# A change to a kernel

A Trainium2 kernel in raw Bass. Each change is traced through the code before it is run; then its result is given, and at the end why.

## The inputs

From the reference program:

~~~python
D_MODEL = 1024
BATCH = 1
SEQ = 128
DEPTH = 2
DEC_BATCH = 1
DEC_SEQ = 512
PAST_LEN = 128
GRID_W = 64
POOL_WINDOWS = (2, 4, 8, 16)
POOL_GROUPS = 4
POOL_GC = 128
POOL_WIDTH = POOL_GROUPS * POOL_GC
NA_HEADS = 8
NA_HEAD_DIM = 64
NA_WIDTH = NA_HEADS * NA_HEAD_DIM
NA_WIN_ROWS = 8
NA_WIN_COLS = 16
MLA_HEADS = 8
MLA_NOPE_DIM = 64
MLA_ROPE_DIM = 32
MLA_V_DIM = 64
MLA_QK_DIM = MLA_NOPE_DIM + MLA_ROPE_DIM
MLA_Q_LORA = 384
MLA_KV_LORA = 256
MLA_WIDTH = MLA_HEADS * MLA_V_DIM
N_BRANCHES = 3
BRANCH_WIDTH = 512
IN_SPLIT_SIZES = (POOL_WIDTH, NA_WIDTH, NA_WIDTH, NA_WIDTH, MLA_Q_LORA, MLA_KV_LORA, MLA_ROPE_DIM, N_BRANCHES * D_MODEL)
IN_COLS = POOL_WIDTH + 3 * NA_WIDTH + MLA_Q_LORA + MLA_KV_LORA + MLA_ROPE_DIM + N_BRANCHES * D_MODEL
N_GROUPS = 4
EXPERTS_PER_GROUP = 4
N_EXPERTS = N_GROUPS * EXPERTS_PER_GROUP
TOP_K = 2
EXPERT_FF = 256
ROPE_BASE = 10000.0
EPS = 1e-6
Q_BLOCK = 128
NEG_INF = -1e30
kernel_name = 'hybrid_diffusion_prefix_step'
~~~

The reference program's inputs, by name, type and shape:

~~~text
x_prompt: float32 [1, 128, 1024]
x_sample: float32 [1, 512, 1024]
cache_na_k: float32 [1, 2, 128, 8, 64]
cache_na_v: float32 [1, 2, 128, 8, 64]
cache_mla_ckv: float32 [1, 2, 128, 256]
cache_mla_kpe: float32 [1, 2, 128, 32]
c: float32 [1, 1024]
c_ctx: float32 [1024]
w_mod: float32 [2, 1024, 6144]
b_mod: float32 [2, 6144]
g_pre_mix: float32 [2, 1024]
g_post_mix: float32 [2, 1024]
g_pre_ffn: float32 [2, 1024]
g_post_ffn: float32 [2, 1024]
w_in: float32 [2, 1024, 5792]
w_pool: float32 [2, 4, 128, 128]
pool_scale: float32 [2, 512]
na_rpb: float32 [2, 8, 15, 31]
mla_q_norm: float32 [2, 384]
mla_w_uq: float32 [2, 384, 768]
mla_kv_norm: float32 [2, 256]
mla_w_ukv: float32 [2, 256, 1024]
w_branch: float32 [2, 3, 512, 1024]
w_out: float32 [2, 1024, 1024]
w_group_router: float32 [2, 1024, 4]
w_expert_router: float32 [2, 1024, 16]
w_exp_gate: float32 [2, 16, 1024, 256]
w_exp_up: float32 [2, 16, 1024, 256]
w_exp_down: float32 [2, 16, 256, 1024]
~~~

## The kernel

This version passes the check below. Parts that the changes do not touch are left out, as marked.

~~~python
import concourse.bass as bass
from concourse import mybir
from contextlib import ExitStack
from collections import namedtuple
F32 = mybir.dt.float32
F32R = mybir.dt.float32r
U32 = mybir.dt.uint32
ALU = mybir.AluOpType
ACT = mybir.ActivationFunctionType
AX_X = mybir.AxisListType.X
ds = bass.ds
P = 128
D = 1024
KD = D // P
N_CTX, N_LAT = 128, 512
T = N_CTX + N_LAT
TT = T // P
# ... lines 18 to 35 left out
MT, MW = 2, 256
EPS = 1e-6
NG, EG = 4, 4
NE = NG * EG
FF = 256
FT = FF // P
# ... lines 42 to 46 left out
BLOCK = P
NB = (2 * T + NE * (BLOCK - 1)) // BLOCK
# ... lines 49 to 53 left out
NUNIT = 6
UNIT = 2048
# ... lines 56 to 61 left out
BRANCHES = (1, 2, 0)
# ... lines 63 to 77 left out
def mods_of(L):
    return NMOD if L + 1 < DEPTH else N_OWN
# ... lines 80 to 146 left out
def bass_hybrid_step(nc, x0, k_cache_t, v_cache, ckv_cache_t, kpe_cache_t, c_t, mod_aux, w_mod, w_in, w_pool,
# ... lines 148 to 150 left out
    with ExitStack() as ctx:
        sems = []
        def sem(name):
            s = ctx.enter_context(nc.semaphore(name))
            sems.append(s)
            return s
        def sb(name, shape, dt=F32):
            return ctx.enter_context(nc.sbuf_tensor(name, shape, dt))
        def twins(name, n):
            with nc.sbuf_tensor(name + "_r", [P, n], F32R) as as_r:
                pass
            return sb(name, [P, n]), as_r
        ring, ring_r = twins("ring", NUNIT * UNIT)
        hT, hT_r = twins("hT", KD * T)
        ysT, ysT_r = twins("ysT", 2 * NM * T)
# ... lines 166 to 170 left out
        r1, r1_r = twins("r1", R1_W)
        PART = KD * 256
        mid, mid_r = twins("mid", 4 * PART)
# ... lines 174 to 182 left out
        ids = sb("ids", [P, 64], U32)
        def view(buf, at, n, **kw):
            v = buf[:, at:at + n]
            if kw:
                (name, size), = kw.items()
                v = v.rearrange(f"p ({name} z) -> p {name} z", **{name: size})
            return v
# ... lines 190 to 201 left out
        xt = view(r1, KD * T, TT * D, t=TT)
# ... lines 203 to 244 left out
        st_ml = view(r1, KEPT + 2 * T, MW)
# ... lines 246 to 248 left out
        st_in = view(r1, NQ_W + T_W, MW)
        aux = [aux_na] * N_NA + [aux_ml] * (N_IN - N_NA) + [view(extra, 0, 2 * MW), view(u_sb, 2 * D, 2 * MW)] * 3
# ... lines 251 to 261 stand in the diff
        gb2 = [view(r1, 4 * D, D), view(r1, 13 * D, D)]
        mix_squares = view(r1, 12 * D, D)
        picks = [view(ysT, 2 * t * D, 2 * D, a=2) if t < 2 else view(r1, (0, 2, 10)[t - 2] * D, 2 * D, a=2) for t in range(TT)]
        assert 10 * D >= 2 * KD * T and 12 * D + 4 * FF <= R1_W
# ... lines 266 to 273 left out
        ident, tri, ones = const("ident"), const("tri"), const("ones")
# ... lines 275 to 310 left out
        n_e, blocks, blk_end, blk_start = sm(NE), sm(NE), sm(NE), sm(NE)
        bexp, npair_f, halves = sm(NB), sm(1), sm(NB // 2)
# ... lines 313 to 319 stand in the diff
        opair = ctx.enter_context(nc.psum_tensor("opair", [P, 1024], F32))
        MID = 512 - T // 2
# ... lines 322 to 324 left out
        spare = 2 * T // BLOCK
        mod_rows = nc.dram_tensor("mod_rows", [2, MOD], F32).ap()
# ... lines 327 to 340 stand in the diff
        def layer_plan(L):
            jobs, chunks = plan_jobs(L), plan_chunks(L)
            own = [ctx.enter_context(nc.semaphore(f"{n}{L}")) for n in SIGNALS]
            many = [[ctx.enter_context(nc.semaphore(f"{n}{L}_{i}")) for i in range(k)]
                    for n, k in (("filled", NPAIR), ("freed", NPAIR), ("landed", NUNIT))]
            return Layer(*own, *many, jobs, {key: i % NPAIR for i, key in enumerate(jobs)},
                         {key: i // NPAIR + 1 for i, key in enumerate(jobs)}, chunks, *plan_ring(chunks))
        layers = [layer_plan(L) for L in range(DEPTH)]
        now = [layers[0]]
        aux_in = [sem(f"aux_in{i}") for i in range(2)]
        mod_row, experts_done = sem("mod_row"), sem("experts_done")
# ... lines 352 to 358 stand in the diff
        q_ready = sem("q_ready")
        c_shifted, c_exped, c_scaled = sem("c_shifted"), sem("c_exped"), sem("c_scaled")
        biased, exped, scaled, pv_done, o_freed = (sem(n) for n in ("biased", "exped", "scaled", "pv_done", "o_freed"))
        y_high_ready, y_parts_ready, b_high_ready, b_parts_ready, summed = (
            sem(n) for n in ("y_high_ready", "y_parts_ready", "b_high_ready", "b_parts_ready", "summed"))
        merged_high_ready, merged_parts_ready, out_high_ready, out_parts_ready = (
            sem(n) for n in ("merged_high_ready", "merged_parts_ready", "out_high_ready", "out_parts_ready"))
        merged, x2_in, gb_in, bc2_in = sem("merged"), sem("x2_in"), sem("gb_in"), sem("bc2_in")
        x2_new, h2_ready, h2_stored = sem("x2_new"), sem("h2_ready"), [sem(f"h2_stored{i}") for i in range(2)]
        routed_a, routed_b, chosen, slots_ready, marks_ready, blocks_ready = (
            sem(n) for n in ("routed_a", "routed_b", "chosen", "slots_ready", "marks_ready", "blocks_ready"))
# ... lines 370 to 376 stand in the diff
        yo_stored = [sem(f"yo_stored{i}") for i in range(2)]
        rows_zeroed = sem("rows_zeroed")
        halved, normed, added = sem("halved"), sem("normed"), sem("added")
        mixed, sq3, root3 = (sem(n) for n in ("mixed", "sq3", "root3"))
        assert [s.num for s in sems] == list(range(sems[0].num, sems[-1].num + 1))
# ... lines 382 to 385 left out
        def await_job(eng, key):
            eng.wait_ge(now[0].filled[now[0].pair_of[key]], now[0].use_of[key])
            return pair[now[0].pair_of[key]]
        def await_read(eng, key):
            eng.wait_ge(now[0].freed[now[0].pair_of[key]], now[0].use_of[key])
        def await_summed(eng, i):
            m, n = MERGE[i]
            done = sum(b == n for _, b in MERGE[:i + 1])
            if n == BRANCHES[0]:
                await_read(eng, ("branch", m, n))
# ... lines 396 to 433 left out
        block = ctx.enter_context(nc.Block())
        @block.sync
        def _(sp):
# ... lines 437 to 439 left out
            for i, j in enumerate(PRO):
                if i == 2:
                    for j2 in range(MT):
                        for a in range(2):
                            sp.dma_start(pro_aux[32 * j2:32 * j2 + 2, :, a * MW:(a + 1) * MW],
# ... lines 445 to 451 stand in the diff
                    if t < TT - 1:
                        sp.wait_ge(added, t + 1)
# ... lines 454 to 456 left out
            for L in range(DEPTH):
# ... lines 458 to 502 left out
                def store_mods(upto):
                    while stored[0] <= min(upto, N_OWN - 1):
# ... lines 505 to 507 left out
                        for i in range(MT):
                            at_ = j * 512 + i * MW
# ... lines 510 to 522 left out
                def load_key_cache():
# ... lines 524 to 526 left out
                    for b in (3, 6):
                        sp.dma_start(nkT[:, :, b * P:(b + 1) * P], k_cache_t[ds(L, 1)].rearrange("a (m p) t -> p (a m) t", p=P)).then_inc(now[0].caches_in, 16)
# ... lines 529 to 534 left out
                else:
# ... lines 536 to 540 left out
                    store_x()
                    load_small()
                    load_key_cache()
# ... lines 544 to 551 stand in the diff
                            sp.wait_ge(now[0].parts_ready, release[1] + 1)
                        else:
                            await_job(sp, release)
                        if before[0] == "mod":
# ... lines 556 to 561 left out
                    if key[0] == "mod":
# ... lines 563 to 575 left out
                        for i in range(MT):
                            sp.dma_start(aux[n][32 * i:32 * i + 2].rearrange("r (a n) -> r a n", a=2),
                                         mod_aux[ds(L + ahead, 1)][:, j:j + 1].rearrange("a b r (s i n) -> i (a b r) s n", s=2, i=MT)[i])\
# ... lines 579 to 600 stand in the diff
        def _(act):
            now[0] = layers[0]
            def token_root(t):
                nc.scalar.activation(squares, xt[:, t, :], ACT.Square, accum_out=ssx[:, t:t + 1]).then_inc(now[0].x_squared, 1)
                act.wait_ge(now[0].x_squared, t + 1)
                nc.scalar.activation(rsx[:, t:t + 1], ssx[:, t:t + 1], ACT.Sqrt, scale=1.0 / D, bias=eps).then_inc(now[0].x_root, 1)
            def tokens_evicted(t):
                ps = await_job(act, ("xt", t))
                if t == 0:
                    ins = nc.scalar.copy(h_high[:, 0, :], ps[:, :])
                else:
                    for out, part in zip(grid_rows(h_high, t), token_rows(ps[:, :].rearrange("p (k n) -> p k n", k=KD))):
                        ins = nc.scalar.copy(out, part)
                ins.then_inc(now[0].h_high_ready, 1)
                nc.scalar.copy(h_t[:, :, t * P:(t + 1) * P], ps[:, :].rearrange("p (k c) -> p k c", k=KD))\
                    .then_inc(now[0].freed[now[0].pair_of[("xt", t)]], 1)
            def split_high(i):
# ... lines 618 to 620 left out
                nc.scalar.copy(half_parts(i)[0], w).then_inc(now[0].high_ready, 1)
            act.wait_ge(cv_in, 16)
            nc.scalar.activation(cols[:, 0:2 * KD], cvraw, ACT.Silu).then_inc(cv_ready, 1)
# ... lines 624 to 629 left out
            for L in range(DEPTH):
                now[0] = layers[L]
# ... lines 632 to 641 stand in the diff
                    if g:
                        c, n = GROUPS[g - 1]
                        await_job(act, ("gate", 4 * c + 3, n))
                    nc.scalar.copy(branch_parts(g)[0], ring_view(ring, key, NM, 512)).then_inc(b_high_ready, 1)
                def branch_input_high(n):
                    for m in range(NM):
# ... lines 648 to 654 stand in the diff
                        if t == 2:
                            split_high(0)
# ... lines 657 to 659 left out
                for m in range(NM):
                    ps = await_job(act, ("nk", m))
                    nc.scalar.copy(nkT[:, m, 0:3 * P], ps[:, TMID:TMID + 3 * P])
                    nc.scalar.copy(nkT[:, m, 4 * P:6 * P], ps[:, TMID + 3 * P:TMID + T]).then_inc(now[0].freed[now[0].pair_of[("nk", m)]], 1)
                    if m % 2:
# ... lines 665 to 672 stand in the diff
                await_read(act, ("nv", 1, 0))
                act.dma_start(layer(o_nv).rearrange("a p n -> p (a n)"), nv[:, 0, :]).then_inc(caches_out, 16)
# ... lines 675 to 716 left out
                def neighbourhood():
                    for i in range(NU + LAG_PV):
# ... lines 719 to 727 left out
                        if i < NU:
                            w = na_width(na_units[i][1])
                            for a in range(2):
                                own = na_probs[i % 3][:, a * w:(a + 1) * w]
# ... lines 732 to 818 left out
                def root(count, dump, values):
                    c = slice(count - 1, count)
                    nc.scalar.activation(dump, values, ACT.Square, accum_out=ss[:, c]).then_inc(sq3, 1)
                    act.wait_ge(sq3, count)
# ... lines 823 to 836 left out
                nc.scalar.activation(e4, e4, ACT.Exp).then_inc(routed_b, 1)
                act.wait_ge(routed_a, 2)
# ... lines 839 to 860 stand in the diff
                for t in range(TT):
                    act.wait_ge(mixed, t + 1)
# ... lines 863 to 869 left out
                if not last_layer(L):
# ... lines 871 to 873 left out
                    act.sem_inc(layer_done, 1)
# ... lines 875 to 877 left out
        def _(dve):
# ... lines 879 to 881 left out
            def selectors():
                for g in range(2):
                    ins = V.tensor_copy(sel[0:2, g * P:(g + 1) * P], ident[0:2, g:g + 1].to_broadcast([2, P]))
# ... lines 885 to 888 left out
            for i, b in enumerate(PRO):
                dve.wait_ge(pro_filled, i + 1)
                for j in range(MT):
                    own = slice(32 * j, 32 * j + 2)
# ... lines 893 to 896 left out
                for j in range(MT):
                    own = slice(32 * j, 32 * j + 2)
# ... lines 899 to 910 left out
            def tokens_remainder(t):
                dve.wait_ge(now[0].h_high_ready, t + 1)
                await_read(dve, ("xt", t))
                for out, high, part in zip(grid_rows(h_low, t), grid_rows(h_high, t), token_rows(h_t[:, :, t * P:(t + 1) * P])):
                    ins = V.tensor_tensor(out, part, high, ALU.subtract)
# ... lines 916 to 921 left out
            for L in range(DEPTH):
                now[0] = layers[L]
                steps = [0]
                def link(ins):
                    ins.then_inc(dve_step, 1)
                    steps[0] += 1
                    dve.wait_ge(dve_step, steps[0])
                def mod_rows_of(n):
# ... lines 930 to 934 left out
                    for i in range(MT):
                        own = slice(32 * i, 32 * i + 2)
                        ins = V.scalar_tensor_tensor(out=modst[n][own], in0=ps[own, 0:MW], scalar=one, in1=aux[n][own, 0:MW],
# ... lines 938 to 940 left out
                    for i in range(MT):
                        own = slice(32 * i, 32 * i + 2)
# ... lines 943 to 978 left out
                def low_transposed(t):
                    ps = await_job(dve, ("lowt", t))
                    tok = slice(t * P, (t + 1) * P)
                    V.tensor_tensor(cqT[:, :, tok], ps[:, 0:QL].rearrange("p (k c) -> p k c", k=QT),
                                    lown[:, 0:QT].unsqueeze(2).to_broadcast([P, QT, P]), ALU.mult)
                    V.tensor_tensor(ckvT[:, :, tok], ps[:, QL:QL + KVL].rearrange("p (k c) -> p k c", k=KVT),
                                    lown[:, QT:QT + KVT].unsqueeze(2).to_broadcast([P, KVT, P]), ALU.mult)
# ... lines 986 to 993 stand in the diff
                    V.tensor_scalar(rs2[:, 2 * t:2 * t + 1], ss2[:, 2 * t:2 * t + 1], 1.0 / QL, EPS, ALU.mult, ALU.add)
                    V.tensor_scalar(rs2[:, 2 * t + 1:2 * t + 2], ss2[:, 2 * t + 1:2 * t + 2], 1.0 / KVL, EPS,
                                    ALU.mult, ALU.add).then_inc(low_ms, 1)
                    dve.wait_ge(low_root, t + 1)
                    link(V.reciprocal(rstd2[:, 2 * t:2 * t + 2], rs2[:, 2 * t:2 * t + 2]))
                    await_read(dve, ("low", t))
# ... lines 1000 to 1003 left out
                    if t:
# ... lines 1005 to 1011 left out
                        last = V.tensor_tensor(kp, kp, rot, ALU.add)
# ... lines 1013 to 1256 left out
                for t in range(TT):
                    last = V.scalar_tensor_tensor(out=slots[:, t, :], in0=blk_start, scalar=float(BLOCK),
# ... lines 1259 to 1265 left out
                link(V.tensor_tensor(reached, both.to_broadcast(n2), const("first").unsqueeze(1).to_broadcast(n2), ALU.is_ge))
# ... lines 1267 to 1271 left out
                for k in range(2):
                    half = in_block[:, k * TT:(k + 1) * TT, :]
                    ins = V.tensor_tensor(half, half, const("tok").unsqueeze(2).to_broadcast([P, TT, NB]), ALU.mult)
                ins.then_inc(marks_ready, 1)
                V.tensor_copy(slot_ids.unsqueeze(2), both).then_inc(slots_ready, 1)
                link(V.tensor_tensor(bcmp, blk_end.unsqueeze(1).to_broadcast([P, NB, NE]),
                                     const("blk").unsqueeze(2).to_broadcast([P, NB, NE]), ALU.is_le))
                link(V.tensor_reduce(bexp, bcmp, AX_X, ALU.add))
                link(V.tensor_scalar(bexp, bexp, float(NE - 1), None, ALU.min))
# ... lines 1281 to 1287 stand in the diff
                ps = await_job(dve, ("list", 0))
                V.tensor_copy(src_ids, ps[:, 0:NB]).then_inc(now[0].freed[now[0].pair_of[("list", 0)]], 1)
                dve.sem_inc(t_filled, 2)
                dve.sem_inc(h_filled, 2)
                dve.sem_inc(y_filled, 2)
                if not last_layer(L):
# ... lines 1294 to 1318 stand in the diff
                def mix(t):
                    a, b = picks[t][:, 0, :], picks[t][:, 1, :]
                    dve.wait_ge(picked[t], 32)
                    V.tensor_scalar(a, a, gate1[:, t, :], None, ALU.mult).then_inc(halved, 1)
                    dve.wait_ge(halved, t + 1)
                    V.scalar_tensor_tensor(out=a, in0=b, scalar=gate2[:, t, :], in1=a, op0=ALU.mult, op1=ALU.add)\
# ... lines 1325 to 1327 left out
                for t in range(TT):
# ... lines 1329 to 1332 left out
                    V.scalar_tensor_tensor(out=a, in0=a, scalar=unit, in1=gb2[min(t, 1)],
                                           op0=ALU.mult, op1=ALU.mult).then_inc(normed, 1)
                    dve.wait_ge(normed, t + 1)
                    V.tensor_tensor(x2[:, t, :], x2[:, t, :], a, ALU.add).then_inc(added if t < TT - 1 else x2_new, 1)
# ... lines 1337 to 1346 left out
        def _(pool):
            now[0] = layers[0]
            G = nc.gpsimd
            pool.wait_ge(consts_in, 16)
            pool.wait_ge(tables_in, 16 * ROWS)
            for L in range(DEPTH):
                now[0] = layers[L]
                steps = [0]
                def link(ins):
                    ins.then_inc(pool_step, 1)
                    steps[0] += 1
                    pool.wait_ge(pool_step, steps[0])
# ... lines 1359 to 1361 left out
                for t in range(TT - 2):
                    pool.wait_ge(now[0].h_high_ready, t + 1)
                    await_read(pool, ("xt", t))
                    if t == 0:
                        ins = G.tensor_tensor(h_low[:, 0, :].rearrange("p (k c) -> p k c", k=KD), h_t[:, :, 0:P],
                                              h_high[:, 0, :].rearrange("p (k c) -> p k c", k=KD), ALU.subtract)
                    else:
                        for out, high, part in zip(grid_rows(h_low, t), grid_rows(h_high, t), token_rows(h_t[:, :, t * P:(t + 1) * P])):
                            ins = G.tensor_tensor(out, part, high, ALU.subtract)
# ... lines 1371 to 1378 stand in the diff
                G.memset(tbr[:, :, 2 * WIN:3 * WIN], 0.0)
                G.tensor_tensor(tbr[:, :, 0:2 * WIN], tbr[:, :, 0:2 * WIN],
                                const("mask")[:, 0:2 * WIN].unsqueeze(1).to_broadcast([P, NH * ROWS, 2 * WIN]), ALU.add)\
                    .then_inc(bias_masked, 1)
                await_read(pool, ("u", NM - 1))
                edge = const("edge").rearrange("p (g a b) -> p g a b", g=NM, a=2)
                for g, w in enumerate(POOL_W):
# ... lines 1386 to 1392 left out
                    for i, (a, b) in enumerate(((C_AT, L_AT), (C_AT + N_CTX - 8, L_AT + N_LAT - 8))):
                        for c in (a, b):
                            ins = G.tensor_tensor(nxt[:, c:c + 8], nxt[:, c:c + 8], edge[:, g, i, :], ALU.mult)
# ... lines 1396 to 1409 left out
                n_pairs = pool.value_load(pair_count[0:1], min_val=1, max_val=NB // 2)
# ... lines 1411 to 1434 left out
        def _(pe):
# ... lines 1436 to 1439 left out
            def mm(out, lhsT, rhs, first, last):
                return nc.tensor.matmul(out, lhsT, rhs, start=first, stop=last, skip_group_check=True)
# ... lines 1442 to 1458 left out
            for L in range(DEPTH):
# ... lines 1460 to 1471 left out
                def three_products(out, w_parts, x_parts, first, last):
                    for j, (a, b) in enumerate(((0, 0), (0, 1), (1, 0))):
                        ins = mm(out, w_parts[a], x_parts[b], first and j == 0, last and j == 2)
                    return ins
# ... lines 1476 to 1506 left out
                for t in range(TT):
# ... lines 1508 to 1516 left out
                    last.then_inc(now[0].filled[now[0].pair_of[("xt", t)]], 1)
# ... lines 1518 to 1520 left out
                for a in range(2):
                    pe.wait_ge(now[0].parts_ready, 3 + a)
                    for t in range(TT):
                        ps = pair_for(pe, ("nv", a, t))
                        for k in range(KD):
                            last = three_products(ps[:, 0:256], [x[:, t, k * P:(k + 1) * P] for x in (h_high, h_low)],
# ... lines 1527 to 1529 left out
                    channels_split(("nq", m), 4 + m // 2, m % 2 * P, by_tile)
                for m in range(NM):
# ... lines 1532 to 1539 stand in the diff
                    tm = ltm[:, t % 2, :]
                    pieces = [(tm[:, k * P:(k + 1) * P], k * P) for k in range(QT + KVT)]
                    pieces.append((tm[:, QL + KVL - HD:LOW], QL + KVL))
# ... lines 1543 to 1569 left out
                def neighbourhood(n_mod):
                    heads = [slice(a * HD, (a + 1) * HD) for a in range(2)]
                    def scores(i):
# ... lines 1573 to 1575 left out
                        if t < TT - 2:
                            first, step = ((1, 1), (2, 2), (4, 1))[t]
                            at_ = (t + 1) * P
# ... lines 1579 to 1581 left out
                        else:
                            at_ = T - P
# ... lines 1584 to 1734 left out
                def count_chosen(_):
# ... lines 1736 to 1739 left out
                    mm(ps[:, 128:128 + TT * NE], ones, cf, True, True).then_inc(now[0].filled[now[0].pair_of[("cnt", 0)]], 1)
                def list_tokens(_):
# ... lines 1742 to 1745 left out
                    last.then_inc(now[0].filled[now[0].pair_of[("list", 0)]], 1)
                steps_of = {"list": list_tokens, "y": out_tile, "ht": tail_turn, "lg": tail_logits, "mod": modulate, "cnt": count_chosen}
                for kind, n in tail_of(L):
                    steps_of[kind](n)
                for key in now[0].jobs[-NPAIR:]:
# ... lines 1751 to 1802 stand in the diff
                    scale_rows()
                    pe.sem_inc(layer_done, 1)
def kernel(**inputs):
# ... lines 1806 to 1852 left out
    tiled = {
# ... lines 1854 to 1859 left out
        "first": np.tile(np.arange(NB + 1) * BLOCK, (P, 1)), "behind": np.tile(np.arange(P) - BLOCK, (P, 1)),
# ... lines 1861 to 1883 left out
~~~

## The check

Each version is built for the chip and then run in the instruction-level simulator with its race detector on. The run must end, and the outputs must be finite and agree with the reference within bounds. A version can fail by a data race, a semaphore race, a deadlock, NaN or inf, wrong values, a read of memory that it has not written, or a refusal by the build. The simulator fills memory that was never written with NaN and refuses most reads of bytes that still belong to an earlier tile.

## Change 1, to the kernel above

~~~diff
--- before.py
+++ after.py
@@ -251,11 +251,14 @@
         modst = [st_in] * N_NA + [st_ml] * (N_IN - N_NA) + [view(r1, tail, MW), view(r1, tail + MW, MW)]+ [view(r1, tail, MW), view(r1, tail + MW, MW)] * 2
         w13 = [view(ring, (1 - s) * 6144, 4096) for s in range(2)]
         w2s = [view(ring, (1 - s) * 6144 + 4096, 2048) for s in range(2)]
+        w13_parts = [(view(mid_r, s * 4096, 4096), view(ring_r, (1 - s) * 6144, 4096)) for s in range(2)]
+        w2_parts = [(view(ysT_r, s * 2048, 2048), view(ring_r, (1 - s) * 6144 + 4096, 2048)) for s in range(2)]
         pro_w = [view(ring, i * SLOT, SLOT, k=KD) for i in range(3)] + [view(hT, 0, SLOT, k=KD)]
         pro_aux = view(ysT, 0, 4 * 2 * MW, a=4)
         pro_st = view(mid, 0, 4 * MW, a=4)
         xg = view(r1, 0, 2 * D, a=2)
-        xgT = view(r1, 2 * D, 2 * D, a=2)
+        xg_parts = [(view(r1_r, (2 + s) * D, D), view(hT_r, s * D, D)) for s in range(2)]
+        hid_parts = [(view(hT_r, 2 * D + s * FF, FF), view(hT_r, 2 * D + (2 + s) * FF, FF)) for s in range(2)]
         yo = view(r1, 10 * D, 2 * D, a=2)
         sil = view(r1, 12 * D, 2 * FF, a=2)
         hid = view(r1, 12 * D + 2 * FF, 2 * FF, a=2)
@@ -313,7 +316,7 @@
         bcmp = view(pp, 0, NB * NE, a=NB)
         slot_ids = ids[:, 0:2 * TT]
         blk_ids = ids[:, 16:16 + NB]
-        pair_count = ids[:, 16 + NB:17 + NB]
+        pair_count, pairs_more = ids[:, 16 + NB:17 + NB], ids[:, 17 + NB:18 + NB]
         src_id = [ids[:, 60:61], ids[:, 61:62]]
         src_ids = sb("src_ids", [P, NB], U32)[:, :]
         pair = [ctx.enter_context(nc.psum_tensor(f"pair{i}", [P, 1024], F32)) for i in range(NPAIR)]
@@ -327,14 +330,14 @@
         h2_rows = nc.dram_tensor("h2_rows", [T, D], F32).ap()
         expert_out = nc.dram_tensor("expert_out", [NB * BLOCK, D], F32).ap()
         consts_in, cv_in, cv_ready, sel_ready = (ctx.enter_context(nc.semaphore(n)) for n in ("consts_in", "cv_in", "cv_ready", "sel_ready"))
-        x_loaded = [ctx.enter_context(nc.semaphore(f"x_loaded{t}")) for t in range(TT)]
+        x_loaded = [ctx.enter_context(nc.semaphore(f"x_loaded{i}")) for i in range(2)]
         x_stored = [ctx.enter_context(nc.semaphore(f"x_stored{i}")) for i in range(2)]
         pro_in = [ctx.enter_context(nc.semaphore(f"pro_in{i}")) for i in range(4)]
         pro_aux_in, pro_filled, pro_step, pro_rows = (
             ctx.enter_context(nc.semaphore(n)) for n in ("pro_aux_in", "pro_filled", "pro_step", "pro_rows"))
         tables_in = ctx.enter_context(nc.semaphore("tables_in"))
         layer_done = ctx.enter_context(nc.semaphore("layer_done"))
-        go = {e: ctx.enter_context(nc.semaphore("go_" + e)) for e in ("pe", "act", "dve", "pool")}
+        resumed = ctx.enter_context(nc.semaphore("resumed"))
         SIGNALS = ("x_squared", "x_root", "unit_ready", "scale_ready", "h_ready", "h_high_ready", "h_parts_ready",
                    "high_ready", "parts_ready", "small_in", "caches_in")
         Layer = namedtuple("Layer", SIGNALS + ("filled", "freed", "landed", "jobs", "pair_of", "use_of", "chunks", "unit_of", "fill_of", "released"))
@@ -352,7 +355,7 @@
         mod_stored = [sem(f"mod_stored{i}") for i in range(2)]
         bias_in, bias_masked = sem("bias_in"), sem("bias_masked")
         pooled, pool_step, kpe_copied = (sem(n) for n in ("pooled", "pool_step", "kpe_copied"))
-        dve_step, act_step = sem("dve_step"), sem("act_step")
+        dve_step = sem("dve_step")
         g_high_ready, g_parts_ready = sem("g_high_ready"), sem("g_parts_ready")
         low_sq, low_ms, low_root, low_scaled = sem("low_sq"), sem("low_ms"), sem("low_root"), sem("low_scaled")
         caches_out, kpe_out = sem("caches_out"), sem("kpe_out")
@@ -370,7 +373,10 @@
         id_ready, ran_on = sem("id_ready"), sem("ran_on")
         xg_in = [sem(f"xg_in{i}") for i in range(2)]
         picked = [sem(f"picked{i}") for i in range(TT)]
+        gate_in = [sem(f"gate_in{i}") for i in range(2)]
         up_in = [sem(f"up_in{i}") for i in range(2)]
+        rounded, w13_ready, w2_ready = sem("rounded"), sem("w13_ready"), sem("w2_ready")
+        hid_turned, down_ready = sem("hid_turned"), sem("down_ready")
         down_in = [sem(f"down_in{i}") for i in range(2)]
         t_filled, t_freed, h_filled, sil_ready, hid_ready, y_filled, y_read = (
             sem(n) for n in ("t_filled", "t_freed", "h_filled", "sil_ready", "hid_ready", "y_filled", "y_read"))
@@ -445,7 +451,7 @@
                                          mod_aux[0, 0:4, :, a * 512 + j2 * MW:a * 512 + (j2 + 1) * MW].rearrange("b r n -> r b n"))\
                                 .then_inc(pro_aux_in, 16)
                     for t in range(TT):
-                        sp.dma_start(xt[:, t, :], x0[t * P:(t + 1) * P, :]).then_inc(x_loaded[t], 16)
+                        sp.dma_start(xt[:, t, :], x0[t * P:(t + 1) * P, :]).then_inc(x_loaded[min(t, 1)], 16)
                 sp.dma_start(pro_w[i], w_mod[0, :, j * 512:(j + 1) * 512].rearrange("(k p) n -> p k n", p=P)).then_inc(pro_in[i], 16)
             def store_x():
                 for t in range(TT):
@@ -544,8 +550,7 @@
                     sp.wait_ge(layer_done, 4)
                     sp.sem_clear(range(sems[0].num, sems[-1].num + 1))
                     sp.sem_clear(layer_done)
-                    for e in ("pe", "act", "dve", "pool"):
-                        sp.sem_inc(go[e], 1)
+                    sp.sem_inc(resumed, 1)
                 for key, _, _, _ in now[0].chunks[3:]:
                     for before, release in now[0].released[key]:
                         if release[0] == "parts":
@@ -579,22 +584,36 @@
                                 .then_inc(aux_in[n % 2], 16)
                 store_mods(N_OWN - 1)
                 sp.wait_ge(blocks_ready, 1)
-                n_pairs = sp.value_load(pair_count[0:1], min_val=1, max_val=NB // 2)
+                n_more = sp.value_load(pairs_more[0:1], min_val=1, max_val=NB // 2 - 2)
                 await_job(sp, ("mod", N_OWN - 1 if last_layer(L) else NMOD - 2))
-                with sp.Fori(0, n_pairs) as it:
-                    for s in range(2):
-                        if s:
-                            await_job(sp, ("mod", mods_of(L) - 1))
-                        e = sp.value_load(blk_ids[0:1, ds(it * 2 + s, 1)], min_val=0, max_val=NE - 1)
-                        sp.wait_ge(h_filled, it * 2 + (s + 1))
-                        for w, at_ in ((w_gate, 0), (w_up, 2048)):
-                            sp.dma_start(w13[s][:, at_:at_ + 2048].rearrange("p (k f) -> p k f", k=KD),
-                                         w[ds(L * NE + e, 1)].rearrange("a (k p) f -> p (a k) f", p=P)).then_inc(up_in[s], 16)
-                        sp.wait_ge(y_filled, it * 2 + (s + 1))
-                        sp.dma_start(w2s[s].rearrange("p (k f) -> p k f", k=FT),
-                                     w_down[ds(L * NE + e, 1)].rearrange("a (k p) f -> p (a k) f", p=P)).then_inc(down_in[s], 16)
+                def expert_of(b):
+                    return sp.value_load(blk_ids[0:1, ds(b, 1)], min_val=0, max_val=NE - 1)
+                def load_up(b, s):
+                    e = expert_of(b)
+                    sp.wait_ge(h_filled, b + 1)
+                    for w, at_, signal in ((w_gate, 0, gate_in), (w_up, 2048, up_in)):
+                        sp.dma_start(w13[s][:, at_:at_ + 2048].rearrange("p (k f) -> p k f", k=KD),
+                                     w[ds(L * NE + e, 1)].rearrange("a (k p) f -> p (a k) f", p=P)).then_inc(signal[s], 16)
+                def load_down(b, s):
+                    e = expert_of(b)
+                    sp.wait_ge(y_filled, b + 1)
+                    sp.dma_start(w2s[s].rearrange("p (k f) -> p k f", k=FT),
+                                 w_down[ds(L * NE + e, 1)].rearrange("a (k p) f -> p (a k) f", p=P)).then_inc(down_in[s], 16)
+                load_up(0, 0)
+                await_job(sp, ("mod", mods_of(L) - 1))
+                load_up(1, 1)
+                load_down(0, 0)
+                def load_pair(b):
+                    load_up(b + 2, 0)
+                    load_down(b + 1, 1)
+                    load_up(b + 3, 1)
+                    load_down(b + 2, 0)
+                with sp.Fori(0, n_more) as it:
+                    load_pair(it * 2)
+                load_pair(n_more * 2)
+                load_down(n_more * 2 + 3, 1)
                 if not last_layer(L):
-                    sp.wait_ge(h_filled, n_pairs * 2 + 2)
+                    sp.wait_ge(h_filled, n_more * 2 + 6)
             store_x()
             await_x_stored(sp, DEPTH)
         @block.scalar
@@ -632,10 +651,6 @@
                 def layer(t):
                     return t[ds(L, 1)]
                 steps = [0]
-                def chain(ins):
-                    ins.then_inc(act_step, 1)
-                    steps[0] += 1
-                    act.wait_ge(act_step, steps[0])
                 def branch_high(g):
                     key = ("branch", *GROUPS[g])
                     await_landed(act, key)
@@ -648,7 +663,8 @@
                         nc.scalar.copy(y_high[n][:, m, :], yT[n][:, m, :]).then_inc(y_high_ready, 1)
                 if L == 0:
                     for t in range(TT):
-                        act.wait_ge(x_loaded[t], 16)
+                        if t < 2:
+                            act.wait_ge(x_loaded[t], 16 * (TT - 1) if t else 16)
                         token_root(t)
                     for t in range(TT):
                         tokens_evicted(t)
@@ -665,8 +681,8 @@
                         split_high(2 + m // 2)
                 await_read(act, ("nk", NM - 1))
                 if L:
-                    act.wait_ge(go["act"], 1)
-                    act.sem_clear(go["act"])
+                    act.wait_ge(resumed, 1)
+                    act.sem_inc(ran_on, 1)
                 act.dma_start(layer(o_nk_t).rearrange("a (m p) t -> p (a m) t", p=P), nkT[:, :, 0:N_CTX]).then_inc(caches_out, 16)
                 split_high(4)
                 split_high(5)
@@ -839,22 +855,58 @@
                 nc.scalar.activation(m2, m2, ACT.Exp).then_inc(routed_b, 1)
                 if L == 0:
                     act.wait_ge(rows_zeroed, 16 * (NB - spare))
-                act.sem_inc(sil_ready, 1)
                 act.sem_inc(y_read, 3)
                 for s in range(2):
                     act.sem_inc(yo_stored[s], 16)
                 out_blocks = expert_out.rearrange("(b p) d -> b p d", p=P)
+                await_read(act, ("list", 0))
                 act.wait_ge(blocks_ready, 1)
-                n_pairs = act.value_load(pair_count[0:1], min_val=1, max_val=NB // 2)
-                with act.Fori(0, n_pairs) as it:
+                n_more = act.value_load(pairs_more[0:1], min_val=1, max_val=NB // 2 - 2)
+                def round_up(s, rnd):
+                    for i, signal in enumerate((gate_in, up_in)):
+                        act.wait_ge(signal[s], rnd * 16 + 16)
+                        nc.scalar.copy(w13_parts[s][0][:, i * 2048:(i + 1) * 2048], w13[s][:, i * 2048:(i + 1) * 2048]).then_inc(rounded, 1)
+                def round_down(s, rnd):
+                    act.wait_ge(down_in[s], rnd * 16 + 16)
+                    nc.scalar.copy(w2_parts[s][0], w2s[s]).then_inc(rounded, 1)
+                def round_tokens(b, s):
+                    act.wait_ge(t_filled, b + 3)
+                    nc.scalar.copy(xg_parts[s][0], pair[0][:, :]).then_inc(rounded, 1)
+                def gate_values(b, s):
+                    act.wait_ge(h_filled, b + 3)
+                    nc.scalar.activation(sil[:, s, :], pair[1][:, s * 512:s * 512 + FF], ACT.Silu).then_inc(sil_ready, 1)
+                def round_hidden(b, s):
+                    act.wait_ge(hid_turned, b + 1)
+                    nc.scalar.copy(hid_parts[s][0], pair[1][:, s * 512:s * 512 + FF]).then_inc(rounded, 1)
+                def store_block(b, s, rnd):
+                    act.wait_ge(y_filled, b + 3)
+                    act.wait_ge(yo_stored[s], rnd * 16 + 16)
+                    nc.scalar.copy(yo[:, s, :], (pair[2], opair)[s][:, :]).then_inc(y_read, 1)
+                    act.wait_ge(y_read, b + 4)
+                    act.dma_start(out_blocks[ds(b, 1)].rearrange("a p d -> p (a d)"), yo[:, s, :]).then_inc(yo_stored[s], 16)
+                for i in range(2):
+                    act.wait_ge(h2_stored[i], 16 * ((TT + 1 - i) // 2))
+                round_up(0, 0)
+                round_tokens(0, 0)
+                round_up(1, 0)
+                def block_rounds(b, s, rnd, first, last):
+                    gate_values(b, s)
+                    if not (last and s):
+                        round_tokens(b + 1, 1 - s)
+                    round_down(s, rnd)
+                    round_hidden(b, s)
+                    if not (first and s == 0):
+                        store_block(b - 1, 1 - s, rnd - 1 + s)
+                    if not last:
+                        round_up(s, rnd + 1)
+                for s in range(2):
+                    block_rounds(s, s, 0, True, False)
+                with act.Fori(0, n_more) as it:
                     for s in range(2):
-                        act.wait_ge(h_filled, it * 2 + (s + 3))
-                        nc.scalar.activation(sil[:, s, :], pair[1][:, s * 512:s * 512 + FF], ACT.Silu).then_inc(sil_ready, 1)
-                        act.wait_ge(y_filled, it * 2 + (s + 3))
-                        act.wait_ge(yo_stored[s], it * 16 + 16)
-                        nc.scalar.copy(yo[:, s, :], (pair[2], opair)[s][:, :]).then_inc(y_read, 1)
-                        act.wait_ge(y_read, it * 2 + (s + 4))
-                        act.dma_start(out_blocks[ds(it * 2 + s, 1)].rearrange("a p d -> p (a d)"), yo[:, s, :]).then_inc(yo_stored[s], 16)
+                        block_rounds(it * 2 + (2 + s), s, it + 1, False, False)
+                for s in range(2):
+                    block_rounds(n_more * 2 + (2 + s), s, n_more + 1, False, True)
+                store_block(n_more * 2 + 3, 1, n_more + 1)
                 if not last_layer(L):
                     now[0] = layers[L + 1]
                     split_high(0)
@@ -986,8 +1038,8 @@
                     V.tensor_copy(kpeT[HD:QKD, tok], ps[HD:QKD, QL + KVL:QL + KVL + P])\
                         .then_inc(now[0].freed[now[0].pair_of[("lowt", t)]], 1)
                 if L:
-                    dve.wait_ge(go["dve"], 1)
-                    dve.sem_clear(go["dve"])
+                    dve.wait_ge(resumed, 1)
+                    dve.sem_inc(ran_on, 1)
                 dve.wait_ge(now[0].small_in, 80)
                 for t in range(TT):
                     dve.wait_ge(low_sq, t + 1)
@@ -1281,7 +1333,9 @@
                 V.tensor_copy(blk_ids, bexp)
                 link(V.tensor_scalar(halves, const("blk")[:, 0:NB:2], blk_end[:, NE - 1:NE], None, ALU.is_lt))
                 link(V.tensor_reduce(npair_f, halves, AX_X, ALU.add))
-                V.tensor_copy(pair_count, npair_f).then_inc(blocks_ready, 1)
+                V.tensor_copy(pair_count, npair_f)
+                link(V.tensor_scalar(npair_f, npair_f, -2.0, None, ALU.add))
+                V.tensor_copy(pairs_more, npair_f).then_inc(blocks_ready, 1)
                 if not last_layer(L):
                     mod_rows_of(N_IN + 3)
                     mod_rows_of(N_IN + 4)
@@ -1294,25 +1348,44 @@
                     mod_rows_of(N_IN + 5)
                     selectors()
                 dve.sem_inc(t_freed, 1)
-                dve.sem_inc(hid_ready, 3)
-                def transposed(b, s):
-                    dve.wait_ge(t_filled, b + 3)
-                    V.tensor_copy(xgT[:, s, :], pair[0][:, :]).then_inc(t_freed, 1)
+                dve.sem_inc(down_ready, 2)
+                def remainder_up(s, count):
+                    for i in range(2):
+                        own = slice(i * 2048, (i + 1) * 2048)
+                        dve.wait_ge(rounded, count + i)
+                        V.tensor_tensor(w13_parts[s][1][:, own], w13[s][:, own], w13_parts[s][0][:, own], ALU.subtract).then_inc(w13_ready, 1)
+                def remainder_down(s, count):
+                    dve.wait_ge(rounded, count)
+                    V.tensor_tensor(w2_parts[s][1], w2s[s], w2_parts[s][0], ALU.subtract).then_inc(w2_ready, 1)
+                def remainder_tokens(s, count):
+                    dve.wait_ge(rounded, count)
+                    V.tensor_tensor(xg_parts[s][1], pair[0][:, :], xg_parts[s][0], ALU.subtract).then_inc(t_freed, 1)
                 def hidden(b, s):
-                    dve.wait_ge(sil_ready, b + 2)
-                    V.tensor_tensor(hid[:, s, :], sil[:, s, :], pair[1][:, s * 512 + FF:s * 512 + 2 * FF], ALU.mult)\
-                        .then_inc(hid_ready, 1)
+                    dve.wait_ge(sil_ready, b + 1)
+                    V.tensor_tensor(hid[:, s, :], sil[:, s, :], pair[1][:, s * 512 + FF:s * 512 + 2 * FF], ALU.mult).then_inc(hid_ready, 1)
+                def remainder_hidden(s, count):
+                    dve.wait_ge(rounded, count)
+                    V.tensor_tensor(hid_parts[s][1], pair[1][:, s * 512:s * 512 + FF], hid_parts[s][0], ALU.subtract).then_inc(down_ready, 1)
                 dve.wait_ge(blocks_ready, 1)
-                n_pairs = dve.value_load(pair_count[0:1], min_val=2, max_val=NB // 2)
-                transposed(0, 0)
-                with dve.Fori(0, n_pairs - 1) as it:
-                    hidden(it * 2, 0)
-                    transposed(it * 2 + 1, 1)
-                    hidden(it * 2 + 1, 1)
-                    transposed(it * 2 + 2, 0)
-                hidden(n_pairs * 2 - 2, 0)
-                transposed(n_pairs * 2 - 1, 1)
-                hidden(n_pairs * 2 - 1, 1)
+                n_more = dve.value_load(pairs_more[0:1], min_val=1, max_val=NB // 2 - 2)
+                remainder_up(0, 1)
+                remainder_tokens(0, 3)
+                remainder_up(1, 4)
+                def block_remainders(b, s, last):
+                    hidden(b, s)
+                    if not (last and s):
+                        remainder_tokens(1 - s, b * 5 + 6)
+                    remainder_down(s, b * 5 + (4 if last and s else 7))
+                    remainder_hidden(s, b * 5 + (5 if last and s else 8))
+                    if not last:
+                        remainder_up(s, b * 5 + 9)
+                for s in range(2):
+                    block_remainders(s, s, False)
+                with dve.Fori(0, n_more) as it:
+                    for s in range(2):
+                        block_remainders(it * 2 + (2 + s), s, False)
+                for s in range(2):
+                    block_remainders(n_more * 2 + (2 + s), s, True)
                 if not last_layer(L):
                     now[0] = layers[L + 1]
                     split_low(0)
@@ -1371,8 +1444,8 @@
                     ins.then_inc(now[0].h_parts_ready, 1)
                 if L:
                     pool.sem_inc(layer_done, 1)
-                    pool.wait_ge(go["pool"], 1)
-                    pool.sem_clear(go["pool"])
+                    pool.wait_ge(resumed, 1)
+                    pool.sem_inc(ran_on, 1)
                 pool.wait_ge(bias_in, 16 * ROWS)
                 tbr = r1[:, NQ_W:NQ_W + T_W].rearrange("p (r c) -> p r c", c=GW)
                 link(G.tensor_copy(tbr[:, :, 3 * WIN:GW], tbr[:, :, WIN // 2:WIN // 2 + WIN]))
@@ -1532,8 +1605,8 @@
                     channels_split(("u", m), 6 + m // 2, m % 2 * P, by_tile)
                 await_read(pe, ("xt", TT - 1))
                 if L:
-                    pe.wait_ge(go["pe"], 1)
-                    pe.sem_clear(go["pe"])
+                    pe.wait_ge(resumed, 1)
+                    pe.sem_inc(ran_on, 1)
                 wa, wb = chunk(("low", 0), KD, LOW // 2), chunk(("low", 1), KD, LOW // 2)
                 def low_transposes(t):
                     pe.wait_ge(low_scaled, t + 1)
@@ -1751,52 +1824,57 @@
                     await_read(pe, key)
                 pe.wait_ge(slots_ready, 1)
                 pe.wait_ge(blocks_ready, 1)
-                n_pairs = pe.value_load(pair_count[0:1], min_val=2, max_val=NB // 2)
+                n_more = pe.value_load(pairs_more[0:1], min_val=1, max_val=NB // 2 - 2)
                 def gathered(b, s, rnd):
                     pe.wait_ge(xg_in[s], rnd * 16 + 16)
                     pe.wait_ge(t_freed, b + 1)
                     for k in range(KD):
                         last = nc.tensor.transpose(pair[0][:, k * P:(k + 1) * P], xg[:, s, k * P:(k + 1) * P], ident)
                     last.then_inc(t_filled, 1)
-                def up(b, s, rnd):
-                    pe.wait_ge(up_in[s], rnd * 32 + 32)
+                def up(b, s):
                     pe.wait_ge(t_freed, b + 2)
-                    pe.wait_ge(hid_ready, b + 2)
-                    for j in range(2 * FT):
-                        w = w13[s][:, (j // FT) * 2048:(j // FT + 1) * 2048].rearrange("p (k f) -> p k f", k=KD)
-                        for k in range(KD):
-                            last = mm(pair[1][:, s * 512 + j * P:s * 512 + (j + 1) * P],
-                                      w[:, k, (j % FT) * P:(j % FT + 1) * P], xgT[:, s, k * P:(k + 1) * P],
-                                      k == 0, k == KD - 1)
+                    pe.wait_ge(down_ready, b + 1)
+                    pe.wait_ge(w13_ready, b * 2 + 2)
+                    w = [x.rearrange("p (j k f) -> p k j f", j=2, k=KD) for x in w13_parts[s]]
+                    for k in range(KD):
+                        last = three_products(pair[1][:, s * 512:(s + 1) * 512], [x[:, k * P:(k + 1) * P] for x in xg_parts[s]],
+                                              [x[:, k] for x in w], k == 0, k == KD - 1)
                     last.then_inc(h_filled, 1)
-                def down(b, s, rnd):
-                    pe.wait_ge(down_in[s], rnd * 16 + 16)
-                    pe.wait_ge(hid_ready, b + 4)
+                def turn_hidden(b, s):
+                    pe.wait_ge(hid_ready, b + 1)
+                    for k in range(FT):
+                        last = nc.tensor.transpose(pair[1][:, s * 512 + k * P:s * 512 + (k + 1) * P], hid[:, s, k * P:(k + 1) * P], ident)
+                    last.then_inc(hid_turned, 1)
+                def down(b, s):
+                    pe.wait_ge(w2_ready, b + 1)
+                    pe.wait_ge(down_ready, b + 3)
                     pe.wait_ge(y_read, b + 2)
                     out = (pair[2], opair)[s]
                     for j in range(2):
                         for k in range(FT):
-                            last = mm(out[:, j * 512:(j + 1) * 512], hid[:, s, k * P:(k + 1) * P],
-                                      w2s[s][:, k * D + j * 512:k * D + (j + 1) * 512], k == 0, k == FT - 1)
+                            last = three_products(out[:, j * 512:(j + 1) * 512], [x[:, k * P:(k + 1) * P] for x in hid_parts[s]],
+                                                  [x[:, k * D + j * 512:k * D + (j + 1) * 512] for x in w2_parts[s]], k == 0, k == FT - 1)
                     last.then_inc(y_filled, 1)
+                def block(b, s, rnd, first, last):
+                    up(b, s)
+                    if not (last and s):
+                        gathered(b + 1, 1 - s, rnd + s)
+                    if not (first and s == 0):
+                        down(b - 1, 1 - s)
+                    turn_hidden(b, s)
                 gathered(0, 0, 0)
-                with pe.Fori(0, n_pairs - 1) as it:
-                    up(it * 2, 0, it)
-                    gathered(it * 2 + 1, 1, it)
-                    down(it * 2, 0, it)
-                    up(it * 2 + 1, 1, it)
-                    gathered(it * 2 + 2, 0, it + 1)
-                    down(it * 2 + 1, 1, it)
-                rnd = n_pairs - 1
-                up(n_pairs * 2 - 2, 0, rnd)
-                gathered(n_pairs * 2 - 1, 1, rnd)
-                down(n_pairs * 2 - 2, 0, rnd)
-                up(n_pairs * 2 - 1, 1, rnd)
-                down(n_pairs * 2 - 1, 1, rnd)
-                pe.wait_ge(y_filled, n_pairs * 2 + 2)
+                for s in range(2):
+                    block(s, s, 0, True, False)
+                with pe.Fori(0, n_more) as it:
+                    for s in range(2):
+                        block(it * 2 + (2 + s), s, it + 1, False, False)
+                for s in range(2):
+                    block(n_more * 2 + (2 + s), s, n_more + 1, False, True)
+                down(n_more * 2 + 3, 1)
+                pe.wait_ge(y_filled, n_more * 2 + 6)
                 if not last_layer(L):
                     pe.sem_inc(experts_done, 1)
-                    pe.wait_ge(y_read, n_pairs * 2 + 3)
+                    pe.wait_ge(y_read, n_more * 2 + 7)
                     pe.wait_ge(mod_row, MT * NMOD)
                     pe.wait_ge(sel_ready, 2)
                     now[0] = layers[L + 1]
~~~

### Trace

1. The hunks in diff order.
- Views: w13_parts (high in mid, low in ring), w2_parts (high in ysT, low in ring), xg_parts (high r1 2D..4D, low hT 0..2D) and hid_parts (hT 2D..3D); xgT goes.
- ids gains the column pairs_more.
- x_loaded shrinks to 2 semaphores. `go` becomes one `resumed`. act_step and `chain` go.
- New semaphores: gate_in, rounded, w13_ready, w2_ready, hid_turned, down_ready.
- SP: expert loads run ahead, with one pair peeled before the loop and one after.
- ACT: roundings, gate, store. DVE: pairs_more and remainders. Pool: `resumed`. PE: three-product up and down, and a transpose of hidden.

2. Extents. mid is 4*2048 = 8192 columns and w13_parts high uses 2*4096 = 8192. ysT is 2*NM*T = 5120 with NM 4, and w2 high uses 4096. hT is 5120; it uses 2048 + 4*256 = 3072. The low halves sit on w13 and w2s in ring at the same offsets. NB by the printed formula is 25, while `const("blk")[:, 0:NB:2]` into NB//2 cells needs an even NB; lines 49 to 53 are left out. At 25 or 26, 17+NB is 42 or 43, below src_id at 60.

3. pairs_more bounds. There are at least 1280/128 = 10 blocks, so 5 pairs and n_more >= 3. The maximum, NB//2 - 2, agrees with the subtraction. npair_f is read by the pair_count copy, then rewritten by the next DVE op, which is linked before the pairs_more copy. blocks_ready is on that last op of the same strict-FIFO engine, so both ids are covered.

4. x_loaded[1] receives four DMAs, 64. ACT waits 16 at t=0 and 16*4 = 64 at t=1, the full total, so the sharing leaves no ambiguous wait. Any other reader is in left-out lines.

5. Resume. SP waits layer_done 4, clears the sems range, clears layer_done, then increments `resumed`, which was created outside that range. L=1 is the only resume, so value 1 never needs clearing. ran_on is inside the range and incremented only after `resumed`. Could a left-out wait count ran_on? No printed line waits on it; this stays open. Semaphores: 8 added, 8 removed.

6. SP loads. h_filled starts at 2, and up(b) makes it b+3. load_up(b) waits b+1, so up(b-2) is done. y_filled works the same way. Order: up0, up1, down0, up2, down1, up3, down2. With n_more=3 the loop loads ups 2 to 7, the tail ups 8 and 9, then down 9. Blocks are 2*(3+2) = 10, as required. The final wait 2*3+6 = 12 equals 2+10. Each gate, up and down DMA has its own semaphore per slot, and the next use of a slot follows PE's read, so the 16-per-round waits are sound.

7. `rounded`. ACT: up(0) gives 1,2; tokens 3; up(1) 4,5; block 0 tokens 6, down 7, hidden 8, up 9,10; block 1 11, 12, 13, 14-15. DVE waits b*5+6, 7, 8, 9 and +1: equal. Last pair, b=8: tokens 46, down 47, hidden 48, no up. b=9: down 49 = 45+4, hidden 50 = 45+5. These match the special cases.

8. Weight and token hazards. DVE overwrites ring in place only after ACT copied it (`rounded`), element for element. ACT overwrites mid only after the new gate/up DMA, which follows up(b-2); that up had waited for w13_ready, so DVE's reads are over too. w13_ready: 2 per block, and up(b) waits 2b+2. w2 has the same chain. round_tokens(b+1) writes xg_parts[1-s], last read by up(b-1); it waits t_filled b+4, set by a transpose after up(b), and the Trainium skill's page on TensorE states that matmuls complete in order. t_freed: initial 1; gathered(b) waits b+1, up(b) waits b+2, both right.

9. pair[1], bank s. up writes all 512 columns. ACT reads the gate, sil_ready b+1; DVE multiplies by columns 256..511, hid_ready b+1; then PE transposes into 0..255, hid_turned b+1; ACT copies; DVE subtracts, down_ready b+3. Each engine waits for the previous one, so does any pair touch one bank at once? up(b+1) uses the other bank, and up(b+2) waits down_ready b+3, which is remainder_hidden(b). The Trainium skill's PSUM page makes same-bank access an error even for reads against reads; here ACT and DVE are strung by `rounded` and sil_ready. pair[0] is strung likewise by t_filled, rounded and t_freed.

10. Removed starting values. sil_ready lost its 1, and hidden waits b+1 instead of b+2. hid_ready lost its 3, and turn_hidden waits b+1. down_ready starts at 2: up(0) waits 1, up(1) 2, up(2) 3 = remainder_hidden(0). Correct.

11. sil, hid and hid_parts reuse. gate(b) follows ACT's hid_turned wait for b-2, after hidden(b-2). hidden(b) follows `rounded` for hidden b-2, after its transpose. round_hidden(b) follows store_block(b-2), which waited y_filled for down(b-2). Closed.

12. Output. y_read starts at 3, store(b) makes it b+4, and down(b) waits b+2, i.e. store(b-2). yo_stored rounds: store(0,0,0), store(1,1,0) from b=2 rnd 1, final store(9,1,4) waits 80 = 16 + 4*16. PE's closing waits: y_filled 12, y_read 13 = 9+4. Good.

13. Cycles. ACT block b: gate needs up(b); tokens needs gathered(b+1), t_freed b+2 already given; round_down(b) needs load_down(b), behind load_up(b+1), behind up(b-1); round_hidden needs turn(b), behind down(b-1), whose inputs came in block b-1. store(b-1) then passes, and round_up needs load_up(b+2), after up(b). PE up(b+2) needs only block b's roundings. No cycle. The first round_up(1) needs SP past the last mod job, which PE runs before its experts and DVE serves before its remainders.

14. Shapes. `p (j k f) -> p k j f`, x[:, k] is [128,2,256], 512 moving elements, one bank. The stationary operand is 128x128 tokens. The result is tokens by FF, hence the transpose before down. Orientation is right. Transposes take F32 operands with ident. VectorE remainders have at most one PSUM input, and their two SBUF inputs start at partition 0.

15. First overwrites of mid, ysT and hT. ACT waits `await_read(act, ("list", 0))`, blocks_ready and all five h2 stores (48 and 32). hT writes by DVE follow rounded 3, after PE's gathered(0), behind all earlier PE work. Whether a last mod matmul reads mid lies in left-out lines; the printed prologue streams w_mod without parts. Afterwards the picks in ysT and r1 follow the stored blocks.

16. Forecast. The riskiest new access is ACT's first write to mid, closed by the list read and the h2_stored waits; next comes ran_on. Every printed count and chain agrees, so a pass is expected, with residual risk in hidden lines.

Verdict before the run: it passes the check (chance of passing: 77 in 100).

### Result

The version passed the check. It also gave the right result on a Trainium2 chip.

## Why change 1 passed

A near version failed with a data race:

~~~text
RaceCondition: Single-core race (core 0)
WRITE(mid_r) without proper synchronization with prior op READ(mid) that updates h2_stored0 to 48, but this WRITE only waited on h2_stored0 >= 32. The prior op is SDMA packets on HWDGE queue of Activation (qActDynamicHW) engines 0,1,2,3,4,5,6,7,8,9,10,11,12,13,14,15 (#26 on engine 0).
Prior Instruction I-1660 : ACT DMACopy wait:S[h2_ready]>=5 out=[dt.float32@h2_rows_set+524288:[[1024, 128], [1, 1024]]] in=[dt.float32@mid_set+2048:[[8192, 128], [1, 1024]]] queue=qActDynamicHW mode=Copy oob_is_err=True cce_op=AluOpType.bypass single_packet=False ant_dge_precooked=True  update:S[h2_stored0]+=16
[cut]
~~~

From that version to this one:

~~~diff
--- before.py
+++ after.py
@@ -885,4 +885,6 @@
                     act.wait_ge(y_read, b + 4)
                     act.dma_start(out_blocks[ds(b, 1)].rearrange("a p d -> p (a d)"), yo[:, s, :]).then_inc(yo_stored[s], 16)
+                for i in range(2):
+                    act.wait_ge(h2_stored[i], 16 * ((TT + 1 - i) // 2))
                 round_up(0, 0)
                 round_tokens(0, 0)
~~~

The place that could most easily have broken is the first reuse of `mid`. `w13_parts` now puts the rounded high half of the gate and up weights there, in `view(mid_r, s * 4096, 4096)`. The last h2 stores still read `mid` by DMA.

The near version lacked only the `for i in range(2)` loop with `act.wait_ge(h2_stored[i], 16 * ((TT + 1 - i) // 2))` before `round_up(0, 0)`. The message reports a WRITE(mid_r) that had waited only for h2_stored0 >= 32, against a store that raises it to 48. That store is I-1660, an ACT DMA out of `mid` issued on h2_ready >= 5. The writer is not named; it is likely the copy in `round_up(0, 0)`.

With TT = 5 the added loop waits for 48 on `h2_stored[0]` and 32 on `h2_stored[1]`. These totals fit five stores that alternate between two semaphores.

ACT issues the store itself, but issue order does not protect the bytes. The DMA skill page says that data has landed only when the full increment has arrived, and that the issuing engine must wait for it. The later `round_up` writes into `mid` follow on the same ACT queue, so the one loop covers them. `await_read(act, ("list", 0))` and `blocks_ready` say nothing of that DMA.

The trace in hindsight. The forecast was right. Step 15 decided it, with "all five h2 stores (48 and 32)" ahead of ACT's first write to `mid`; step 16 names that write the riskiest new access, and the near version's race is on exactly this pair. The `rounded` counts of step 7, the 10 blocks of step 6 and the closing waits 12, 13 and 80 of steps 6 and 12 recount correctly. One sentence of step 13 is false: "PE up(b+2) needs only block b's roundings". `up(b + 2)` also waits for `t_freed` at b+4, which `remainder_tokens` gives for the tokens of block b+2, and ACT rounds those in `block_rounds` of block b+1. That rounding needs only `gathered(b + 2)`, which PE issues right after `up(b + 1)`, so no cycle arises and the step's conclusion stands.

Steps 2, 5 and 15 leave points to left-out lines: whether NB is even, other waits on `ran_on`, and a last mod matmul reading `mid`. The pass shows no fault from them in the checked run, and the separate chip result was right too. The trace's `n_more` = 3 is the least count; which counts ran is not printed.

To carry over. When a change gives a buffer a new compute writer, find every DMA that still reads the buffer and check that the write is ordered after the completion of each of them, as by a wait for its full completion count, even when the same engine issued that DMA.
